# A change to a kernel

A Trainium2 kernel in raw Bass. Each change is traced through the code before it is run; then its result is given, and at the end why.

## The inputs

From the reference program:

~~~python
D_MODEL = 1024
BATCH = 1
SEQ = 512
DEPTH = 2
N_MEM = 256
HEAD_DIM = 64
MIX_WIDTH = 3 * D_MODEL // 4
MIX_HEADS = MIX_WIDTH // HEAD_DIM
MEM_HEADS = 4
MEM_WIDTH = MEM_HEADS * HEAD_DIM
NSA_KV_GROUPS = 4
NSA_GROUP_SIZE = MIX_HEADS // NSA_KV_GROUPS
KV_WIDTH = NSA_KV_GROUPS * HEAD_DIM
CMP_BLOCK = 32
CMP_STRIDE = 16
CMP_HIDDEN = 2 * HEAD_DIM
SEL_BLOCK = 64
SEL_TOPN = 16
WINDOW = 512
NSA_Q_BLOCK = 64
FORCE_SCORE = 1.0e4
NSA_IN = MIX_WIDTH + 6 * KV_WIDTH + 3 * MIX_HEADS + MEM_WIDTH
DECAY_LORA = 64
ICLR_LORA = 64
GATE_LORA = 160
RW_SHIFT = 3 * MIX_WIDTH + DECAY_LORA + ICLR_LORA + GATE_LORA
RW_IN = RW_SHIFT + MEM_WIDTH
GN_EPS = 64e-5
FFN_HIDDEN = -(-8 * D_MODEL // (3 * 256)) * 256
N_NSA = (DEPTH + 1) // 2
N_RWKV = DEPTH // 2
RMS_EPS = 1e-6
NEG_INF = -1e30
DEPTH_2 = 1
MEM_LEN = 256
D_MIX = D_MODEL
SSD_DIM = D_MIX // 2
SSD_HEAD_DIM = 64
SSD_HEADS = SSD_DIM // SSD_HEAD_DIM
SSD_GROUPS = 2
SSD_STATE = 64
CONV_K = 4
CHUNK = 128
SB_HEAD_DIM = 64
def setup_inputs(seed=0):
    out = dict(first_inputs(seed))
    for name, value in second_inputs(seed + 1).items():
        if name != "x":
            out[name + "_2"] = value
    return out
def setup_inputs(seed=0):
    import zlib
    import numpy as np
    out = dict(_drawn_inputs(seed))
    spreads = {}
    factors = {'norm_mem': 7.57,
     'rw_w2': 8.0,
     'rw_k_k': 2.924,
     'rw_lnx_b': 5.107,
     'norm_mix_g_2': 2.809,
     'conv_b_2': 4.397,
     'ssd_norm_g_2': 6.049,
     'sb_norm_g_2': 5.12,
     'norm_xa_g_2': 8.0,
     'norm_mem_g_2': 8.0,
     'norm_ff_g_2': 10.319,
     'final_g_2': 8.081}
    for name, (base, spread) in spreads.items():
        noise = np.random.default_rng([zlib.crc32(name.encode()), seed]).standard_normal(out[name].shape)
        drawn = base * np.exp(spread * noise) if base else spread * noise
        out[name] = __import__('jax').numpy.asarray(drawn.astype(out[name].dtype))
    for name, factor in factors.items():
        out[name] = (out[name] * factor).astype(out[name].dtype)
    return out
~~~

## The kernel

This version passes the check below. Parts that the changes do not touch are left out, as marked.

~~~python
import math
from contextlib import ExitStack
import numpy as np
import concourse.bass as bass
from concourse import mybir
F32 = mybir.dt.float32
F16 = mybir.dt.float16
BF16 = mybir.dt.bfloat16
ALU = mybir.AluOpType
ACT = mybir.ActivationFunctionType
AX = mybir.AxisListType
P = 128
D = 1024
KC = D // P
S = 512
TT = S // P
# ... lines 17 to 25 left out
NCMP = (S - CB) // CS + 1
# ... lines 27 to 35 left out
NCH = S // CH
JP = H1 // 2
SD = 512
SH = 8
# ... lines 40 to 72 left out
        self.n, self.bank, self.eng, self.order = n, n % NBANK, eng, order
        self.split = None
def block_stack(nc, a, out, upto=None):
    ctx = ExitStack()
    with ctx:
        def sb(name, shape, dt=F32):
            return ctx.enter_context(nc.sbuf_tensor(name, shape, dt))
        def sem(name):
            return ctx.enter_context(nc.semaphore(name))
        xT = sb("xT", [P, KC, S])
        h_hi = sb("h_hi", [P, KC, S], F16)
        h_lo = sb("h_lo", [P, KC, S], BF16)
# ... lines 85 to 88 left out
        arena = sb("arena", [P, 54 * S])
        ntmp = sb("ntmp", [P, 2, S])
        ident = sb("ident", [P, P])
        ones = sb("ones", [P, P])
# ... lines 93 to 95 left out
        dist = sb("dist", [P, S])
# ... lines 97 to 110 left out
        eps = sb("eps", [P, 6])
# ... lines 112 to 118 left out
        rsb = sb("rsb", [P, S])
        small = sb("small", [P, 6, 32])
        gates = small[:, :, :].rearrange("p a b -> p (a b)")[:, 0:TT * 36].rearrange("p (t n) -> p t n", t=TT)
        banks = ctx.enter_context(nc.psum_tensor("banks", [P, 8, S], F32))
        bank = [banks[:, i, :] for i in range(8)]
        def blk(first, n=1, width=S):
            v = arena[:, first * S:first * S + n * width]
            return v.rearrange("p (n w) -> p n w", n=n)
        def parts(first, n, width=S):
            m = n * width // 2
            return tuple(arena[:, first * S + i * m:first * S + (i + 1) * m].bitcast(dt)
# ... lines 130 to 235 left out
        sf_y = sem("sf_y")
# ... lines 237 to 243 left out
        sb_logits = sem("sb_logits")
# ... lines 245 to 249 left out
        sb_weight = sem("sb_weight")
        sb_pv = sem("sb_pv")
        sb_out = sem("sb_out")
# ... lines 253 to 266 left out
        tiles, order = [], {"v": 0, "a": 0}
# ... lines 268 to 326 left out
        def columns(w, c0, n, k=KC):
# ... lines 328 to 389 left out
        def deferred(src, dst, gain, accs, n=S, k=KC, eps_col=0, rows=None, colr=None, gains=None):
            dn = dict(bias=eps[:, eps_col:eps_col + 1],
                      src=src, dst=dst, gain=gain, accs=accs, n=n, k=k, eps=eps_col, rows=rows, colr=colr, gains=gains,
# ... lines 393 to 401 left out
        def feature_tile(w, c, width, h, eng, n=S, k=KC, m=P):
# ... lines 403 to 424 left out
        n1a = deferred(xT, hT, ("norm1", 0), [acc_a], rows=rsb[:, :], colr=rcol[:, 0:TT])
# ... lines 426 to 522 left out
        for c in range(6):
            ob = bank[6 + c % 2]
            heads = [6 * (c // 3) + c % 3, 6 * (c // 3) + 3 + c % 3]
            for i in QORDER:
                for kind, (kT_, v_) in enumerate(((ksT, vs), (kwT, vw))):
                    N = (i + 1) * P
                    dd = dist[:, (TT - 1 - i) * P:S]
# ... lines 530 to 592 left out
        pair_at = [NSET * M * i if i < FP - 1 else 48 * S for i in range(FP)]
# ... lines 594 to 601 left out
        rest_in = [[arena[:, b * S + i * M:b * S + (i + 1) * M].bitcast(dt) for b in (46, 47)] + [h_[:, k, :] for k in range(KC)]
                   for i, (dt, h_) in enumerate(((F16, h_hi), (BF16, h_lo)))]
        def swiglu(l):
            nm = deferred(xT, hF, ("norm2", l * KC), [acc_a], rows=rsb[:, :])
# ... lines 606 to 621 left out
        def out_pair(w_dram, pr):
# ... lines 623 to 625 left out
            return dict(n=pr, first=first(), ts=ts, ps=ps, banks=[b_[0], b_[3], b_[1], b_[2]])
# ... lines 627 to 631 left out
        n1b = deferred(xT, hT, ("norm1", KC), [acc_a], rows=rsb[:, :])
# ... lines 633 to 698 left out
        mix = [arena[:, b * S:(b + JP) * S].bitcast(dt).rearrange("p (k w) -> p k w", k=JP)[:, :, 0:S]
# ... lines 700 to 702 left out
        o_ = 36 * S
# ... lines 704 to 748 left out
            t, mm, v = token_tile(w, 0, M, mn2, range(2), "va"[b % 2])
            mem2_jobs.append((t, mm, vx[:, :, b * M:b * M + M], v, range(2)))
        ffn[1][2] += [out_pair(a["w_ffn_out"][1], pr) for pr in range(2, 4)]
        n1f = deferred(xT, hT, ("norm_mix_g_2", 0), [acc_a, acc_b], rows=r1row, colr=rcol[:, 0:TT], gains=("final_norm", 0))
        ffn[1].append(n1f)
        tz2 = blk(24, 2)
        zT, xbc, q2, k2, v2 = blk(0, 4), blk(4, 6), blk(10, 4), blk(14, 4), blk(18, 4)
        wi2 = a["w_in_2"][0]
        z_jobs, conv_jobs, qkv_jobs = [], [], []
        for b in range(2):
            w = columns(wi2, b * M, M)
            for c in range(2):
                t, mm, v = feature_tile(w, c * P, P, hT, "v")
                z_jobs.append((t, mm, zT[:, 2 * b + c, :], v))
        for b in range(3):
            w = columns(wi2, 512 + b * M, M)
            for c in range(2):
                t, mm, v = feature_tile(w, c * P, P, hT, "v")
                if not conv_jobs:
                    t.bank, v = 7, bank[7][:]
                    mm = [(v, mm[0][1])]
                conv_jobs.append((t, mm, xbc[:, 2 * b + c, :], v, 2 * b + c))
        w = columns(wi2, 1280, 8)
        dt_job = token_tile(w, 0, 8, hT, range(TT), "v")
        for c0, dst, sc in ((1288, q2, HD ** -0.5), (1800, k2, 1.0)):
            if dst is k2:
                xd_tiles = [tile("v") for _ in range(4)]
                bt_tile = tile("a")
                ac_tile = tile("v")
                gram_tiles = [tile("va"[i]) for i in range(2)]
            for b in range(2):
                w = columns(wi2, c0 + b * M, M)
                for c in range(2):
                    t, mm, v = feature_tile(w, c * P, P, hT, "v")
                    qkv_jobs.append((t, mm, dst[:, 2 * b + c, :], v, sc))
        for b in range(2):
            w = columns(wi2, 2312 + b * M, M)
            for i in range(2):
                t, mm, v = token_tile(w, 0, M, hT, range(2 * i, 2 * i + 2), "va"[i % 2])
                qkv_jobs.append((t, mm, v2[:, 2 * i:2 * i + 2, b * M:b * M + M], v, range(2 * i, 2 * i + 2)))
        XD, Btok = blk(24, 4), blk(28)[:, 0, :]
        half_blocks = [second[i // 3][:, i % 3 * S:i % 3 * S + S] for i in range(6)]
        half_blocks += [t_[:, 6:8, :].rearrange("p k s -> p (k s)").bitcast(F32) for t_ in (h_hi, h_lo)]
        SEG, MM_, ER, CT = (half_blocks[2 * i:2 * i + 2] for i in range(4))
        XDD = blk(22)[:, 0, :]
        GR = [blk(i)[:, 0, :] for i in (23, 53)]
        SST = state[:, 0:4, :]
        yS = xbc
        nssd = dict(j="ssd", c=0, k=4, sem=ssd_low)
        NP = SH // 2
        unit_pair = lambda u: (u // 4, 3 - u % 4)
        wide = lambda first, u: blk(first, 5)[:, :, :].rearrange("p a w -> p (a w)")[
            :, (0, 2, 6, 12)[u % 4] * P:(0, 2, 6, 12)[u % 4] * P + 2 * (u % 4 + 1) * P].rearrange("p (w n) -> p w n", w=2)
# ... lines 802 to 810 stand in the diff
        tzo = blk(48, 2)
        n2b = deferred(xT, hF, ("norm_xa_g_2", 0), [acc_a], eps_col=1, rows=rsb[:, :])
        qx = blk(0, 4)
        xq_jobs = []
        for b in range(2):
            w = columns(a["w_xq_2"][0], b * M, M)
            for c in range(2):
                t, mm, v = feature_tile(w, c * P, P, hF, "v")
                xq_jobs.append((t, mm, qx[:, 2 * b + c, :], v, P ** -0.5))
        att_stage["xa"] = [len(groups)]
        for h in range(XH):
            ob = bank[6 + h % 2]
            for i2 in range(2):
                group((8, 10, 12, 20), (14, 16, 18), N=M, gates=None, first=None, ob=(i2 == 0), copy_v=False,
                      units=[dict(slope=1.0, q=qx[:, h, i * P:i * P + P], k=kxT[:, h, :], D=zeros[:, :], o=ob[:, i * P:i * P + P],
                                  start=True, v=[vx[:, t, h * P:h * P + P] for t in range(2)])
                             for i in (2 * i2, 2 * i2 + 1)],
                      evac=(ob, h) if i2 == 1 else None)
        att_stage["xa"].append(len(groups))
        first_banks("xa")
        wxo_jobs = residual(a["w_xo_2"][0], hT, 4)
        n2c = deferred(xT, hF, ("norm_ff_g_2", 0), [acc_a], eps_col=1, rows=rsb[:, :])
        ff1_jobs = []
        for b in range(16):
            w = columns(a["w_ff1_2"][0], b * M, M)
            for c in range(2):
                t, mm, v = feature_tile(w, c * P, P, hF, "v")
                ff1_jobs.append((t, mm, 2 * b + c, v))
        NREST = FFT - FT
        ff_pairs = []
        for pr in range(4):
            wf2 = a["w_ff2_2"][0]
            ts = [tile("v") for _ in range(2)]
            ps = [(summed_panel(min(4, FP - k0), woven_rows(wf2, pr, k0, min(4, FP - k0))), k0, min(4, FP - k0)) for k0 in range(0, FP, 4)]
            rest = [(columns(wf2[(FT + k0) * P:(FT + k0 + 5) * P, :], pr * M, M, 5), k0, 5) for k0 in range(0, NREST, 5)]
            b_ = [6, 7, 4, 5] if pr % 2 else [(ts[0].n + i) % NBANK for i in range(4)]
            ff_pairs.append(dict(n=pr, first=first(), ts=ts, ps=ps, rest=rest, banks=[b_[0], b_[3], b_[1], b_[2]]))
        yT = blk(36, 8)
        n2f = deferred(xT, (yT,), ("final_g_2", 0), [acc_a], eps_col=1, colr=rcol[:, 0:TT])
        out_sb = blk(0, 4, D)
        out_tiles = [(tile("va"[i // TT]), i % TT, i // TT) for i in range(2 * TT)]
        for (t, _, _), b in zip(out_tiles[TT:], (4, 6, 7, out_tiles[0][0].bank)):
            t.bank = b
        own_bank = [nsa_q[NBANK][0], conv_jobs[0][0]]
        for i, t in enumerate(mem2_tiles):
            t.bank = 4 + i
            own_bank.append(t)
        own_bank += upper
        for jobs in (rw_jobs, z_jobs, mem2_jobs, out_tiles):
            own_bank += [j[0] for j in jobs[0:NBANK]]
        nread = 0
        for jobs, pairs in ((ffn[0][1], ffn[0][2]), (ffn[1][1], ffn[1][2])):
            for st in [j[3] for j in jobs if j[3] is not None]:
# ... lines 864 to 914 left out
            def link(ins):
                n[0] += 1
                ins.then_inc(s_, 1)
                eng.wait_ge(s_, n[0])
# ... lines 919 to 945 left out
        def _(pool):
# ... lines 947 to 959 left out
            link(ms(ones[:], 1.0))
            link(ms(nones[:], -1.0))
            for i, e in enumerate((EPS1, EPS2, EPS_GN, 1.0, 1e-24, -1e-24)):
                link(ms(eps[:, i:i + 1], e))
# ... lines 964 to 982 left out
            for n, (t, _, dst, _, c) in enumerate(cmp_jobs):
                pool.wait_ge(evac_v, t.order + 1)
                p0 = POS + n // 2 * CS
                for hf in range(2):
                    s_, nb = slice(hf * HD, hf * HD + HD), S // CS - hf
# ... lines 988 to 1011 left out
            link(nc.gpsimd.iota(dist[:], pattern=[[1, S]], base=-(S - P), channel_multiplier=-1,
                                allow_small_or_imprecise_dtypes=True))
            link(aff(out=dist[:], in_=dist[:], compare_op=ALU.is_ge, fill=NEG, base=S - P, pattern=[[-1, S]],
# ... lines 1015 to 1033 left out
            link(ms(keep[:, 0:S:CH], 0.0))
# ... lines 1035 to 1086 left out
            pool.wait_ge(sf_y, TT)
            for k in range(4):
                nc.gpsimd.tensor_tensor(yS[:, k, :], yS[:, k, :], zT[:, k, :], ALU.mult).then_inc(ssd_gated, 1)
            pool.wait_ge(ssd_gated, 4)
            pool.wait_ge(ssd_root, 1)
            for k in range(4):
                nc.gpsimd.tensor_tensor(zT[:, k, :], yS[:, k, :], rsb[:, :], ALU.mult).then_inc(ssd_scaled, 1)
# ... lines 1094 to 1099 left out
        def _(pe):
# ... lines 1101 to 1131 left out
            def row_sums(dn):
                pe.wait_ge(d_sum, dn["a0"] + (dn["k"] - 1) * len(dn["accs"]))
                for i, acc in enumerate(dn["accs"]):
                    if dn["rows"] is not None:
                        last = mm(bank[(4, 6)[i]][:, 0:dn["n"]], ones[:], acc, start=True, stop=True)
                    if dn["colr"] is not None:
                        for tt in range(dn["n"] // P):
                            c = 8 * i + tt
                            last = mm(bank[5][:, c:c + 1], acc[:, tt * P:tt * P + P], ones[:, 0:1], start=True, stop=True)
# ... lines 1141 to 1176 left out
            def products_of(pr, l, before, root_of=None):
                    ts, ps, (x0, x1, x2, x3) = pr["ts"], pr["ps"], pr["banks"]
# ... lines 1179 to 1265 left out
                            last = nc.tensor.transpose(bank[4 + w][:, t * P:t * P + P], g["P"][w][:, t * P:t * P + P], ident[:])
# ... lines 1267 to 1450 left out
                        last = nc.tensor.transpose(bank[6][:, w * M + t * P:w * M + t * P + P], g["P"][w][:, t * P:t * P + P], ident[:])
# ... lines 1452 to 1507 left out
            AR = arena[:, 0:24 * S].rearrange("p (w j t) -> p w j t", w=4, j=6)
# ... lines 1509 to 1613 left out
                    last = mm(v, p[0], p[1], start=False, stop=(i == 3 * JP - 1), skip_group_check=True)
                last.then_inc(acc_full, 1)
            gemm(wo_jobs[1][EARLY:])
            swiglu_pe(ffn[1])
            read_out(pe, ffn[1][2][2]["ts"][0:1])
            gemm_ahead(z_jobs[0:3], n1f)
            gemm(z_jobs[3:], None, n1f)
            gemm(conv_jobs)
            gemm([dt_job])
            def ssd_tokens():
                pe.wait_ge(conv_a, 12)
                for c, t in enumerate(xd_tiles):
                    turned(t, [(bank[t.bank][:, k * P:k * P + P], xbc[:, k, c * P:c * P + P]) for k in range(4)])
                turned(bt_tile, [(bank[bt_tile.bank][:, c * P:c * P + P], xbc[:, 4, c * P:c * P + P]) for c in range(4)])
                pe.wait_ge(sd_v, 1)
                opened(ac_tile)
                mm(bank[ac_tile.bank][:, 0:32], triu[:], small[:, 1, :], start=True, stop=True)
                mm(bank[ac_tile.bank][:, 32:64], ones[:], small[:, 1, :], start=True, stop=True).then_inc(acc_full, 1)
                for g, t in enumerate(gram_tiles):
                    opened(t)
                    for c in range(TT):
                        cs = slice(c * P, c * P + P)
                        last = mm(bank[t.bank][:, cs], xbc[sides[g], 4, cs], xbc[sides[g], 5, cs], start=True, stop=True)
                    last.then_inc(acc_full, 1)
            def ssd_rows(H):
                c, g = divmod(H, 2)
                if H:
                    pe.wait_ge(sc_seg, H)
                for h in range(4):
                    k = c * 8 + 4 * g + h
                    last = mm(bank[0][:, h * P:h * P + P], small[:, 1, k:k + 1].broadcast_to([P, P]), triu[:], start=True, stop=True)
                last.then_inc(sc_rows, 1)
            def ssd_out(c):
                pe.wait_ge(sc_m, 2 * c + 2)
                pe.wait_ge(ssd_ct, 2 * c + 2)
                if c:
                    pe.wait_ge(sf_y, c)
                    pe.wait_ge(sf_s, c)
                yo = lambda h: bank[1 + h // 4][sides[h % 2], (h // 2 % 2) * P:(h // 2 % 2) * P + P]
                for h in range(SH):
                    last = mm(yo(h), XD[:, c, h * HD:h * HD + HD], MM_[h // 4][:, (h % 4) * P:(h % 4) * P + P],
                              start=(h % 4 < 2), stop=(c == 0), skip_group_check=True)
                for h in (0, 5, 2, 7, 4, 1, 6, 3) if c else ():
                    gs = slice(h // 4 * HD, h // 4 * HD + HD)
                    last = mm(yo(h), SST[gs, h % 4, :], CT[c % 2][gs, (h % 4) * P:(h % 4) * P + P], start=False, stop=True,
                              skip_group_check=True)
                if c + 1 < TT:
                    pe.wait_ge(ssd_xdd, c + 1)
                    for g in range(SG):
                        last = mm(bank[2][g * HD:g * HD + HD, 256:512], Btok[:, c * P + g * HD:c * P + g * HD + HD],
                                  XDD[:, g * 256:g * 256 + 256], start=True, stop=True)
                last.then_inc(sf_ty, 1)
            def logits(u):
# ... lines 1667 to 1674 stand in the diff
                    last = mm(Zv(u)[:, w, :], k2[sides[w], p, js * P:js * P + P], q2[sides[w], p, js * P:S], start=True, stop=True)
                last.then_inc(sb_logits, 1)
            def later(u):
                p, js = unit_pair(u)
                pe.wait_ge(sb_soft, u + 1)
                more = dict(start=False, stop=False, skip_group_check=True)
                for w in range(2):
                    mm(Zv(u)[:, w, 0:P], ident16, hide16, **more)
                for jj in range(js + 1, 4):
                    for w in range(2):
                        mm(Zv(u)[:, w, (jj - js) * P:], nones[:], SPv(u - (jj - js))[:, w, :], **more)
                more["stop"] = True
                for w in range(2):
                    last = mm(Zv(u)[:, w, :], ntril, SPv(u)[:, w, :], **more)
                last.then_inc(sb_sums, 1)
            def sb_values(p):
                pe.wait_ge(sb_weight, 4 * p + 4)
                if p:
                    pe.wait_ge(sb_out, p)
                for js in range(4):
                    for w in range(2):
                        h = 2 * p + w
                        last = mm(bank[value_bank(p)][sides[w], js * P:S], v2[:, js, h * HD:h * HD + HD], WTv(4 * p + 3 - js)[:, w, :],
                                  start=(js == 0), stop=(js == 3))
                last.then_inc(sb_pv, 1)
            def first_logits():
                read_out(pe, jobs_of(qkv_jobs[0:-4]))
                for u in range(2):
                    logits(u)
            gemm(qkv_jobs, then={3: ssd_tokens, len(qkv_jobs) - 2: first_logits})
            read_out(pe, xd_tiles + [bt_tile, ac_tile])
            read_out(pe, jobs_of(qkv_jobs[0:-1]))
            pe.wait_ge(consts, 4)
            ssd_rows(0)
            later(0)
            read_out(pe, jobs_of(qkv_jobs[-1:]))
            ssd_rows(1)
            for u in range(1, 4 * NP):
                if 1 < u < 2 * TT - 1:
                    ssd_rows(u + 1)
                if u in (3, 5, 7, 9):
                    ssd_out((u - 3) // 2)
                if u % 4 == 1 and u >= 5:
                    sb_values(u // 4 - 1)
                if u < DEEP:
# ... lines 1720 to 1729 stand in the diff
                    last.then_inc(ssd_sum, 1)
            pe.wait_ge(ssd_root, 1)
            pe.wait_ge(sf_y, TT)
            pe.wait_ge(sb_out, NP - 1)
            pe.wait_ge(sb_weight, 4 * NP - 1)
            gemm(wout_jobs[0], nssd, then={0: lambda: sb_values(NP - 1)})
            gemm(wout_jobs[1], nsb, nsb)
            def xa_scores():
                read_out(pe, jobs_of(xq_jobs[0:1]))
                for g in groups[att_stage["xa"][0]:att_stage["xa"][0] + AHEAD_SCORES]:
                    scores(g)
            gemm(xq_jobs, n2b, n2b, then={2: xa_scores})
            read_out(pe, jobs_of(xq_jobs))
            attention("xa", AHEAD_SCORES, [lambda: None] + [lambda n=n: begun(wxo_jobs[n], "xa", 6, nout[0] - 2) for n in range(NBANK)])
            pe.wait_ge(att_out, nout[0])
            for j in wxo_jobs[0:NBANK]:
                finished(j, 6)
            gemm(wxo_jobs[NBANK:])
            gemm(ff1_jobs, n2c, n2c)
            for pr in ff_pairs:
                if pr["n"] >= 2:
                    read_out(pe, ff_pairs[pr["n"] - 2]["ts"][0:2])
                products_of(pr, 2, NBANK if pr["n"] == 0 else None)
            read_out(pe, ff_pairs[2]["ts"][0:2])
            def turned_out(t, tt, kh):
                pe.wait_ge(d_hi, n2f["c"] + 4 * kh + 4)
                for k in range(4):
                    last = nc.tensor.transpose(bank[t.bank][:, k * P:k * P + P], yT[:, kh * 4 + k, tt * P:tt * P + P], ident[:])
                last.then_inc(acc_full, 1)
            for t, tt, kh in out_tiles[0:TT]:
                opened(t)
                turned_out(t, tt, kh)
            for t, tt, kh in out_tiles[TT:-1]:
                turned_out(t, tt, kh)
            row_sums(n2f)
            read_out(pe, [out_tiles[0][0]])
            turned_out(*out_tiles[-1])
        @block.scalar
        def _(act):
            A = nc.scalar.activation
            link = chained(act, chain_a)
            at = [0]
            def split_to(m):
                while at[0] <= m:
                    w = splits[at[0]]
                    raw, hi, _ = w["flat"]
                    if w["sums"] is None:
                        act.wait_ge(landed[w["slot"]], w["level"])
                    else:
                        act.wait_ge(w_sum, w["nsum"] + (1 if w["sums"] == "first" else 3))
                    if w["opens"] and w["unit"]["n"] >= NSPLIT:
                        act.wait_ge(*units[w["unit"]["n"] - NSPLIT]["read"])
                    A(hi, raw, ACT.Copy).then_inc(split_hi, 1)
                    at[0] += 1
            def tile_in(t):
# ... lines 1785 to 1806 left out
            def root(dn):
# ... lines 1808 to 1814 left out
                for dst, src in pieces:
                    last = A(dst, src, ACT.Ln, scale=sc, bias=dn["bias"])
# ... lines 1817 to 1846 left out
            def plain(jobs, then={}, n0=0):
                nlist = n0
                for i, (t, _, dst, v, sc) in enumerate(jobs):
# ... lines 1850 to 1854 left out
                    elif t.eng == "a":
# ... lines 1856 to 1858 left out
            def probs(g):
# ... lines 1860 to 1862 left out
                for w in range(2):
                    act.wait_ge(att_max, 2 * n + w + 1)
                    last = A(g["P"][w][:, 0:g["N"]], g["s"][w][:, 0:g["N"]], ACT.Exp, scale=-1.0,
                             bias=g["st"][:, 0, w:w + 1], accum_out=g["st"][:, 2, w:w + 1])
# ... lines 1867 to 1963 left out
            def swiglu_act(f, jw):
# ... lines 1965 to 2014 left out
                for pr in pairs:
# ... lines 2016 to 2034 left out
                    A(pair_t[:, 0:2, :], sets(bank[pr["banks"][0]][:]), ACT.Copy).then_inc(first_copied, 1)
# ... lines 2036 to 2052 left out
            def lora_hidden():
# ... lines 2054 to 2060 left out
                for v in low_:
                    last = A(v, v, ACT.Ln, bias=eps[0:v.shape[0], 3:4])
# ... lines 2063 to 2066 left out
            def lora(j):
                t, to = rp_tiles[j], (bonT[:, j, :], bT[:, j, :])
                for i, (n, c0) in enumerate((("w", 0), ("a", 6))):
                    tile_in(t[n])
                    A(to[i], bank[t[n].bank][:], ACT.Exp, scale=-1.0, bias=ncols[:, c0 + j:c0 + j + 1]).then_inc(evac_a, 1)
                copy_out(t["g"], gT[:, j, :], bank[t["g"].bank][:])
                act.wait_ge(evac_a, t["a"].order + 1)
                for v in to:
                    last = A(v, v, ACT.Ln, bias=eps[:, 3:4])
# ... lines 2076 to 2085 left out
            def mem_probs(g):
# ... lines 2087 to 2089 left out
                for w in range(2):
                    act.wait_ge(att_max, 2 * n + w + 1)
                    last = A(g["P"][w], g["s"][w], ACT.Exp, scale=-1.0,
                             bias=g["st"][:, 0, w:w + 1], accum_out=g["st"][:, 2, w:w + 1])
# ... lines 2094 to 2099 left out
            def rp_guard(j):
                t = rp_tiles[j]["n"]
                tile_in(t)
                A(tmp[j][0], bank[t.bank][:], ACT.Relu, bias=eps[:, 5:6]).then_inc(evac_a, 1)
            def rp_factors(j):
                t2_, t3_, t4_, t5_, t6_ = tmp[j]
                act.wait_ge(evac_a, rp_tiles[j]["n"].order + 1)
                link(A(t2_, t2_, ACT.Ln, bias=eps[:, 4:5]))
                act.wait_ge(rp_sigma, j + 1)
                A(t3_, bT[:, j, :], ACT.Identity, scale=col("rw_k_a", j), bias=omu[:, 21 + j:22 + j])
# ... lines 2110 to 2151 left out
            def gn_logs(d):
                act.wait_ge(gn_sum, d + 1)
                A(chunk(bT, d), jn(bank[7][:, 0:384]), ACT.Ln, scale=1.0 / HD, bias=eps[:, 2:3]).then_inc(gn_log, 1)
# ... lines 2155 to 2160 left out
            for c in range(NCH + 1):
# ... lines 2162 to 2176 left out
                for l in range(1, 6):
# ... lines 2178 to 2185 left out
                    elif l == 1:
                        gn_logs(c - 1)
                    elif l == 2:
# ... lines 2189 to 2201 left out
            link(A(acc_b, acc_b, ACT.Ln, scale=1.0 / D, bias=eps[:, 1:2]))
            link(A(rcol[:, 4:8], rcol[:, 4:8], ACT.Ln, scale=1.0 / D, bias=eps[:, 1:2]))
# ... lines 2204 to 2211 left out
            for n, (t, _, dst, v, c) in enumerate(conv_jobs):
                split_to(splits_until(t.split + AHEAD, t.split))
                act.wait_ge(evac_v, t.order + 1)
                A(dst, tz2[:, n % 2, :], ACT.Identity, scale=col("conv_w_2", 18 + c), bias=col("conv_b_2", c)).then_inc(conv_a, 1)
# ... lines 2216 to 2220 left out
            def ssd_steps():
                A(bcast[:, 44:52], bcast[:, 44:52], ACT.Exp)
                act.wait_ge(gates_ready, 2)
                link(A(small[:, 2, :], small[:, 2, :], ACT.Exp))
                A(small[:, 2, :], small[:, 2, :], ACT.Ln, bias=eps[:, 3:4]).then_inc(sd_a, 1)
            def ssd_tokens():
                copy_out(bt_tile, Btok, bank[bt_tile.bank][:])
                copy_out(gram_tiles[1], GR[1], bank[gram_tiles[1].bank][:])
            def ssd_decays():
                act.wait_ge(sd_v, 2)
                A(small[:, 3:5, :], small[:, 3:5, :], ACT.Exp).then_inc(sd_a, 1)
            def soft(u):
                act.wait_ge(sb_min, u + 1)
                A(SPv(u), SPv(u), ACT.Exp).then_inc(sb_exp, 1)
                act.wait_ge(sb_exp, u + 1)
                A(SPv(u), SPv(u), ACT.Ln, bias=eps[:, 3:4]).then_inc(sb_ln, 1)
            def ssd_er(H):
                act.wait_ge(sc_rows, H + 1)
                if H >= 2:
                    act.wait_ge(ssd_ct, H - 1)
                A(ER[H % 2], bank[0], ACT.Exp).then_inc(sc_er, 1)
            def ssd_e(H):
                c, g = divmod(H, 2)
                act.wait_ge(sc_seg, H + 1)
                for h in range(4):
                    k = c * 8 + 4 * g + h
                    v = SEG[g][:, h * P:h * P + P]
                    last = A(v, v, ACT.Exp, bias=small[:, 5, k:k + 1])
                last.then_inc(sc_e, 1)
            def weights(u):
                act.wait_ge(sb_sums, u + 1)
                if u >= 8:
                    act.wait_ge(sb_pv, u // 4 - 1)
                A(WTv(u), Zv(u), ACT.Exp).then_inc(sb_weight, 1)
            def first_soft():
                for u in range(2):
                    soft(u)
            plain(qkv_jobs, {0: ssd_steps, 3: ssd_tokens, 4: ssd_decays, len(qkv_jobs) - 2: first_soft})
            m0 = wout_jobs[0][0][0].split
            ssd_er(0)
            weights(0)
            ssd_er(1)
            ssd_e(0)
            for u in range(1, 4 * NP):
                if u + 1 < 2 * TT:
                    ssd_er(u + 1)
                if u < 2 * TT:
                    ssd_e(u)
                if u in (3, 5, 7):
                    split_to(splits_until(m0 + (u - 3) // 2, m0))
                if u in (11, 12):
                    for k in range(2 * (u - 11), 2 * (u - 11) + 2):
                        act.wait_ge(ssd_gated, k + 1)
                        A(zT[:, k, :], yS[:, k, :], ACT.Square).then_inc(ssd_sq, 1)
                if u == 13:
                    act.wait_ge(ssd_sum, 1)
                    link(A(rsb[:, :], bank[0], ACT.Ln, scale=1.0 / SD, bias=eps[:, 1:2]))
                    A(rsb[:, :], rsb[:, :], ACT.Exp, scale=-0.5).then_inc(ssd_root, 1)
                if u in (10, 14):
                    k = (u - 10) // 4
                    if k == 0:
                        act.wait_ge(sf_ty, TT)
                    act.wait_ge(sb_out, k + 1)
                    high(nsb, k)
# ... lines 2285 to 2297 stand in the diff
            act.wait_ge(sb_out, NP)
            high(nsb, 3)
            square(nsb, 3)
            for t, _, _, _ in wout_jobs[0]:
                split_to(splits_until(t.split + AHEAD, t.split))
            root(nsb).then_inc(d_root, 1)
            prepare(n2b, added(wout_jobs[1]))
            root(n2b).then_inc(d_root, 1)
            plain(xq_jobs)
            attention("xa")
            prepare(n2c, added(wxo_jobs))
            root(n2c).then_inc(d_root, 1)
            for n, (t, _, j, v) in enumerate(ff1_jobs):
                split_to(splits_until(t.split + AHEAD, t.split))
                if n % 2 == 0 and 0 < n <= FT:
                    pair_high(2, n // 2 - 1)
                if n > FT:
                    hidden(n - FT - 1)
            hidden(NREST - 1)
            split_to(ff_ends[0])
            def ff_normed(pr):
                for k in (2 * pr["n"], 2 * pr["n"] + 1):
                    act.wait_ge(evac_v, pr["ts"][k % 2].order + 1)
                    high(n2f, k)
                    square(n2f, k)
            for pr in ff_pairs:
                for i in range(5):
                    split_to(ff_next(pr, i))
                    if i == 1 and pr["n"]:
                        ff_normed(ff_pairs[pr["n"] - 1])
                    if i == 2:
                        if pr["n"]:
                            act.wait_ge(evac_v, ff_pairs[pr["n"] - 1]["ts"][1].order + 1)
                        act.wait_ge(first_done, pr["first"])
                        A(last_t[:, 0:2, :], sets(bank[pr["banks"][0]][:]), ACT.Copy).then_inc(first_copied, 1)
            ff_normed(ff_pairs[3])
            root(n2f).then_inc(d_root, 1)
            act.wait_ge(d_root, n2f["r"] + 1)
            for t, tt, kh in out_tiles:
                if t.eng == "a":
                    tile_in(t)
                    A(out_sb[:, tt, kh * 512:kh * 512 + 512], bank[t.bank][:], ACT.Identity,
                      scale=rcol[:, tt:tt + 1]).then_inc(evac_a, 1)
        @block.vector
        def _(dve):
            V = nc.vector
            link = chained(dve, chain_v)
            at = [0]
            def split_to(m):
                while at[0] <= m:
                    w = splits[at[0]]
                    raw, hi, lo_ = w["flat"]
                    if w["sums"] == "first":
# ... lines 2351 to 2381 left out
            def plain(jobs, rows=rsb[:, :], c0=0, then={}, n0=0):
                back = None
                for i, (t, _, dst, v, sc) in enumerate(jobs):
# ... lines 2385 to 2394 left out
                    elif t.eng == "v":
# ... lines 2396 to 2504 left out
            for n, (t, _, dst, v, c) in enumerate(cmp_jobs):
                split_to(splits_until(t.split + AHEAD, t.split))
                tile_in(t)
                for g in range(2):
                    gs = slice(g * HD, g * HD + HD)
                    V.scalar_tensor_tensor(dst[0:HD, 2 * c + g, :], v[gs, :], 1.0 / HS, rsb[gs, :], ALU.mult, ALU.mult)
                    last = V.scalar_tensor_tensor(dst[HD:P, 2 * c + g, 0:S - CS], v[gs, CS:S], 1.0 / HS, rsb[gs, CS:S],
# ... lines 2512 to 2615 left out
            def block_gate(st, gate):
# ... lines 2617 to 2627 left out
                V.scalar_tensor_tensor(gate, gate, 1.0 / HS, rsb[:, :], ALU.mult, ALU.mult).then_inc(evac_v, 1)
# ... lines 2629 to 2631 left out
            def pair_added(l, pr):
                k = 2 * pr["n"]
                ts, (x0, x1, x2, x3) = pr["ts"], [sets(bank[b_][:]) for b_ in pr["banks"]]
# ... lines 2635 to 2647 left out
            def swiglu_dve(f):
                nm, jobs, pairs, l, then = f
                for g_, u_, e_, st, w in jobs:
# ... lines 2651 to 2659 left out
                    else:
                        V.scalar_tensor_tensor(gate_b[e_ % 2], g_[2], 1.0 / HS, rsb[:, :], ALU.mult, ALU.mult).then_inc(evac_v, 1)
                    if hf and i:
                        pair_low(l, i - 1)
                    if st is not None:
                        V.scalar_tensor_tensor(sets(up_b[e_ % 2]), term_t[:, 1:4:2, :], -PROD_SCALE / HS, sets(rsb[:, :]),
                                               ALU.mult, ALU.mult).then_inc(evac_v, 1)
                    else:
                        dve.wait_ge(acc_full, u_[0].n + 1)
                        V.scalar_tensor_tensor(up_b[e_ % 2], u_[2], PROD_SCALE / HS, rsb[:, :], ALU.mult, ALU.mult).then_inc(evac_v, 1)
# ... lines 2670 to 2723 left out
            def mix_shifted(n):
                _, _, dst, _, j, m = shift_jobs[n]
                dve.wait_ge(shifted, n + 1)
                V.scalar_tensor_tensor(dst[:, 1:S], tzr[0:m, n % 2, 0:S - 1], MUC(j)[0:m], dst[:, 1:S],
# ... lines 2728 to 2739 left out
                V.tensor_scalar(g["P"][0], g["P"][0], st[:, 3, 0:1], None, ALU.mult).then_inc(att_weight, 1)
# ... lines 2741 to 2760 left out
            def rp_rest(j):
# ... lines 2762 to 2767 left out
                V.tensor_copy(pc[:, j, :], t5_[:, CH - 1:S:CH])
# ... lines 2769 to 2799 left out
            for i, (t, _, dst, v, j, m) in enumerate(rw_jobs):
# ... lines 2801 to 2804 left out
                if j is None:
                    V.scalar_tensor_tensor(dst, v, m / HS, rsb[:, :], ALU.mult, ALU.mult).then_inc(evac_v, 1)
                else:
                    if n >= 2:
                        dve.wait_ge(mixed, n - 1)
                    V.scalar_tensor_tensor(tzr[0:m, n % 2, :], v, 1.0 / HS, rsb[0:m, :], ALU.mult, ALU.mult).then_inc(evac_v, 1)
# ... lines 2811 to 2940 left out
            V.tensor_tensor(rsb[:, :], r1row, acc_b, ALU.mult)
# ... lines 2942 to 2945 left out
            def conv_taps(n):
# ... lines 2947 to 2949 left out
                for s_ in (1, 2):
                    link(V.scalar_tensor_tensor(dst[:, s_:S], v[:, 0:S - s_], col("conv_w_2", 6 * (3 - s_) + c), dst[:, s_:S],
                                                ALU.mult, ALU.add))
                V.scalar_tensor_tensor(dst[:, 3:S], v[:, 0:S - 3], col("conv_w_2", c), dst[:, 3:S],
                                       ALU.mult, ALU.add).then_inc(conv_v, 1)
            for n, (t, _, dst, v) in enumerate(z_jobs):
# ... lines 2956 to 2958 left out
                V.scalar_tensor_tensor(tz2[:, n % 2, :], v, 1.0 / HS, rsb[:, :], ALU.mult, ALU.mult).then_inc(evac_v, 1)
                V.scalar_tensor_tensor(xT[:, 4 + n, :], xT[:, 4 + n, :], col("final_norm", 4 + n), r1row, ALU.mult, ALU.mult)
            for n, (t, _, dst, v, c) in enumerate(conv_jobs):
# ... lines 2962 to 2966 left out
                V.scalar_tensor_tensor(tz2[:, n % 2, :], v, 1.0 / HS, rsb[:, :], ALU.mult, ALU.mult).then_inc(evac_v, 1)
# ... lines 2968 to 3005 left out
                V.tensor_tensor(q4(SEG[H % 2]), q4(bank[0]), hide_gt.unsqueeze(1).broadcast_to([P, 4, P]), ALU.add).then_inc(sc_seg, 1)
            def ssd_m(H):
                c, g = divmod(H, 2)
                dve.wait_ge(sc_e, H + 1)
                if H == 0:
                    read_out(dve, gram_tiles)
                if c:
                    dve.wait_ge(sf_ty, c)
                V.tensor_tensor(q4(MM_[g]), q4(SEG[g]), GR[g][:, c * P:c * P + P].unsqueeze(1).broadcast_to([P, 4, P]),
                                ALU.mult).then_inc(sc_m, 1)
            def ssd_finish(c):
                cs = slice(c * P, c * P + P)
                dve.wait_ge(sf_ty, c + 1)
                for k in range(4):
                    last = V.scalar_tensor_tensor(yS[:, k, cs], xbc[:, k, cs], dskip[:, k:k + 1], bank[1 + k // 2][:, (k % 2) * P:(k % 2) * P + P],
                                                  ALU.mult, ALU.add)
                last.then_inc(sf_y, 1)
            def ssd_state(c):
                dve.wait_ge(sf_ty, c + 1)
                for g in range(2):
                    gs = slice(g * HD, g * HD + HD)
                    pv_ = bank[2][gs, 256:512].rearrange("p (h d) -> p h d", h=4)
                    cd = small[gs, 4, c * 8 + 4 * g:c * 8 + 4 * g + 4].unsqueeze(2).broadcast_to([HD, 4, HD])
                    if c == 0:
                        last = V.tensor_copy(SST[gs], pv_)
                    else:
                        link(V.tensor_tensor(SST[gs], SST[gs], cd, ALU.mult))
                        last = V.tensor_tensor(SST[gs], SST[gs], pv_, ALU.add)
                last.then_inc(sf_s, 1)
            def bounded(u):
                dve.wait_ge(sb_logits, u + 1)
                if u >= 8:
                    dve.wait_ge(sb_sums, 4 * (u // 4 - 1))
                V.tensor_scalar(SPv(u), Zv(u), 80.0, None, ALU.min).then_inc(sb_min, 1)
            def softened(u):
                dve.wait_ge(sb_ln, u + 1)
                link(V.tensor_tensor(SPv(u), SPv(u), Zv(u), ALU.max))
                dg = SPv(u)[:, :, 0:P]
                V.tensor_tensor(dg, dg, triu_s.unsqueeze(1).broadcast_to([P, 2, P]), ALU.mult).then_inc(sb_soft, 1)
            def first_softened():
                dve.wait_ge(sd_a, 2)
                dve.wait_ge(consts, 4)
                bounded(0)
                bounded(1)
                softened(0)
            plain(qkv_jobs, then={0: ssd_steps, 3: ssd_tokens, len(qkv_jobs) - 2: first_softened})
            m0 = wout_jobs[0][0][0].split
            ssd_seg(0)
            ssd_seg(1)
            for u in range(1, 4 * NP):
                if u <= DEEP:
                    softened(u)
                if 1 <= u <= 2 * TT:
# ... lines 3059 to 3068 stand in the diff
                    ssd_finish((u - 3) // 2)
                if u in (3, 5, 7):
# ... lines 3071 to 3077 stand in the diff
                    low(nsb, (u - 11) // 4)
            for k in range(4):
                dve.wait_ge(ssd_cast, k + 1)
                V.scalar_tensor_tensor(h_lo[:, k, :], zT[:, k, :], col("ssd_norm_g_2", k), h_hi[:, k, :],
                                       ALU.mult, ALU.subtract).then_inc(ssd_low, 1)
            dve.wait_ge(sb_pv, NP)
            V.tensor_copy(yB[:, 3, :], bank[value_bank(NP - 1)]).then_inc(sb_out, 1)
            low(nsb, 2)
            low(nsb, 3)
            if upto == "sb":
                return
            for t, _, k, v in wout_jobs[0]:
                tile_in(t)
                V.tensor_tensor(xT[:, k, :], xT[:, k, :], v, ALU.add).then_inc(evac_v, 1)
            dve.wait_ge(d_root, nsb["r"] + 1)
            for n, (t, _, k, v) in enumerate(wout_jobs[1]):
                tile_in(t)
                if n >= 2:
                    dve.wait_ge(evac_v, wout_jobs[1][n - 2][0].order + 1)
                link(V.scalar_tensor_tensor(tzo[:, n % 2, :], v, 1.0 / HS, rsb[:, :], ALU.mult, ALU.mult))
                V.tensor_tensor(xT[:, k, :], xT[:, k, :], tzo[:, n % 2, :], ALU.add).then_inc(evac_v, 1)
                if k:
                    low(n2b, k - 1)
            low(n2b, KC - 1)
            m = xq_jobs[0][0].split
            split_to(splits_until(m + AHEAD, m))
            dve.wait_ge(d_root, n2b["r"] + 1)
            plain(xq_jobs, then={2: lambda: [shape(g) for g in groups[att_stage["xa"][0]:att_stage["xa"][0] + AHEAD_SCORES]]})
            attention("xa", AHEAD_SCORES)
            add_residual(wxo_jobs, n2c)
            for n, (t, _, j, v) in enumerate(ff1_jobs):
                tile_in(t)
                if n == 0:
                    dve.wait_ge(d_root, n2c["r"] + 1)
                i, hf = divmod(j, 2)
                if 2 <= j < FT + 2:
                    dve.wait_ge(q_prod, 2 * FT + j - 1)
                elif j >= FT + 2:
                    dve.wait_ge(hid_f32, j - FT - 1)
                V.scalar_tensor_tensor(gate_b[hf], v, FF_SCALE / HS, rsb[:, :], ALU.mult, ALU.mult).then_inc(evac_v, 1)
                if hf and 1 <= i <= FP:
                    pair_low(2, i - 1)
                if j > FT:
                    hidden(j - FT - 1)
                dve.wait_ge(evac_v, t.order + 1)
                if j < FT:
                    if i >= 2:
                        dve.wait_ge(q_lo, 2 * FP + i - 1)
                    g_ = sets(gate_b[hf])
                    V.scalar_tensor_tensor(QB[i % 2][:, 1:3, :] if hf else QB[i % 2][:, 0:8:7, :], g_, 0.0, g_, ALU.max,
                                           ALU.mult).then_inc(q_prod, 1)
                    if hf:
                        pair_mixed(2, i)
# ... lines 3131 to 3136 left out
            for pr in ff_pairs:
                k, ts, (x0, x1, x2, x3) = 2 * pr["n"], pr["ts"], [sets(bank[b_][:]) for b_ in pr["banks"]]
# ... lines 3139 to 3163 left out
_OUT = (1, S, D)
# ... lines 3165 to 3177 left out
~~~

## The check

Each version is built for the chip and then run in the instruction-level simulator with its race detector on. The run must end, and the outputs must be finite and agree with the reference within bounds. A version can fail by a data race, a semaphore race, a deadlock, NaN or inf, wrong values, a read of memory that it has not written, or a refusal by the build. The simulator fills memory that was never written with NaN and refuses most reads of bytes that still belong to an earlier tile.

## Change 1, to the kernel above

~~~diff
--- before.py
+++ after.py
@@ -802,9 +802,10 @@
         SPv = lambda u: wide((29, 34)[u // 4 % 2], u)
         WTv = lambda u: wide((39, 48)[u // 4 % 2], u)
         DEEP = 11
-        z_banks = [(4, 6)[u % 2] if u < DEEP else (1, 6, 4)[(u - DEEP) % 3] for u in range(4 * NP)]
-        Zv = lambda u: banks[:, z_banks[u]:z_banks[u] + 2, (3 - u % 4) * P:S]
-        value_bank = lambda p: 3 if p < NP - 1 else 4
+        z_banks = [(4, 6)[u % 2] if u < DEEP else (0, 2, 3, 6, 4)[u - DEEP] for u in range(4 * NP)]
+        Zv = lambda u: (bank[z_banks[u]][:, 0:2 * (u % 4 + 1) * P].rearrange("p (w n) -> p w n", w=2) if u in (12, 13)
+                        else banks[:, z_banks[u]:z_banks[u] + 2, (3 - u % 4) * P:S])
+        value_bank = lambda p: (3, 3, 1, 4)[p]
         yB = q2
         nsb = deferred(yB, (h_hi[:, 4:8, :], h_lo[:, 4:8, :]), ("sb_norm_g_2", 0), [blk(53)[:, 0, :]], k=4, eps_col=1, rows=rsb[:, :])
         wout_jobs = [residual(a["w_out_2"][0][hf * SD:hf * SD + SD, :], [x[:, 4 * hf:4 * hf + 4, :] for x in hT], 4) for hf in range(2)]
@@ -1667,8 +1668,12 @@
                 p, js = unit_pair(u)
                 if u == DEEP:
                     pe.wait_ge(sf_y, TT)
-                elif u > DEEP:
-                    pe.wait_ge(sb_weight, u - 2)
+                elif u == 12:
+                    pe.wait_ge(sf_y, TT)
+                elif u == 13:
+                    pe.wait_ge(sb_out, 2)
+                elif u > 13:
+                    pe.wait_ge(sb_weight, u - 4)
                 elif u >= 2:
                     pe.wait_ge(sb_weight, u - 1)
                 for w in range(2):
@@ -1720,10 +1725,14 @@
                     logits(u + 1)
                 if u == 1:
                     ssd_rows(2)
+                if u == DEEP - 1:
+                    logits(12)
+                    logits(13)
                 later(u)
-                if DEEP - 1 <= u < 4 * NP - 2:
-                    logits(u + 2)
+                if u in (DEEP - 1, DEEP):
+                    logits(u + 4)
                 if u == 12:
+                    pe.wait_ge(sb_weight, DEEP + 1)
                     for k in range(4):
                         pe.wait_ge(ssd_sq, k + 1)
                         last = mm(bank[0], ones[:], zT[:, k, :], start=(k == 0), stop=(k == 3))
@@ -2285,13 +2294,13 @@
                     square(nsb, k)
                 if u < DEEP:
                     soft(u + 1)
-                if u == 15:
-                    for k in range(4):
+                if DEEP - 1 <= u < 4 * NP - 2:
+                    soft(u + 2)
+                if u >= 14:
+                    for k in range(2 * (u - 14), 2 * (u - 14) + 2):
                         act.wait_ge(ssd_scaled, k + 1)
                         A(h_hi[:, k, :], zT[:, k, :], ACT.Identity, scale=col("ssd_norm_g_2", k)).then_inc(ssd_cast, 1)
                 weights(u)
-                if DEEP - 1 <= u < 4 * NP - 2:
-                    soft(u + 2)
             act.wait_ge(sb_out, 3)
             high(nsb, 2)
             square(nsb, 2)
@@ -3059,10 +3068,10 @@
                     ssd_m(u - 1)
                 if u < DEEP:
                     bounded(u + 1)
+                if DEEP - 1 <= u < 4 * NP - 2:
+                    bounded(u + 2)
                 if DEEP <= u < 4 * NP - 1:
                     softened(u + 1)
-                if DEEP - 1 <= u < 4 * NP - 2:
-                    bounded(u + 2)
                 if u + 1 < 2 * TT:
                     ssd_seg(u + 1)
                 if u in (3, 5, 7, 9):
@@ -3071,7 +3080,7 @@
                     ssd_state((u - 3) // 2)
                 if u % 4 == 1 and u >= 5:
                     dve.wait_ge(sb_pv, u // 4)
-                    V.tensor_copy(yB[:, u // 4 - 1, :], bank[3]).then_inc(sb_out, 1)
+                    V.tensor_copy(yB[:, u // 4 - 1, :], bank[value_bank(u // 4 - 1)]).then_inc(sb_out, 1)
                 if u in (4, 6, 8):
                     split_to(splits_until(m0 + (u - 4) // 2, m0))
                 if u in (11, 15):
~~~

### Trace

**1. The diff, hunk by hunk.**
- 802: `z_banks` for units 11..15 becomes 0, 2, 3, 6, 4. `Zv` packs both w halves into one bank for u = 12 and 13. `value_bank` becomes 3, 3, 1, 4.
- 1667: PE waits in `logits`: 11 and 12 on `sf_y`, 13 on `sb_out` 2, 14 and 15 on `sb_weight` 10 and 11.
- 1720: PE issues logits(12) and (13) before later(10), then 14 and 15 after later(10) and later(11). A wait on `sb_weight` 12 comes before the `bank[0]` sum.
- 2285: ACT moves soft(u+2) before weights(u) and splits the `ssd_cast` writes over u = 14 and 15.
- 3059: DVE issues bounded(u+2) before softened(u+1).
- 3071: the yB copy reads `bank[value_bank(...)]`.

**2. Shapes of the new views.**
u=11: u%4=3, banks 0 and 1, columns 0:512. u=12: bank 2, columns 0:256, halves of 128. u=13: bank 3, columns 0:512, halves of 256. u=14: banks 6 and 7, columns 128:512. u=15: banks 4 and 5, columns 0:512. `SPv` and `WTv` give [P, 2, (u%4+1)·128], which matches. Each matmul output stays within one bank.

**3. Is each bank free when its logits are written?**
- Bank 1 (u=11) and bank 2 (u=12): the last `yo` groups are read by ssd_finish(3), which raises `sf_y` to 4. The state columns 256:512 of bank 2 are last read by ssd_state(2) at DVE u=7, earlier on the same queue.
- Bank 0 (u=11): ssd_out(3) had waited on `sc_m` 8 and `ssd_ct` 8. The first follows `sc_e` 8 and so `sc_seg` 8. The line that raises `ssd_ct` is left out; the passing code has no reader of bank 0 later than ssd_seg(7) until the sum.
- Bank 3 (u=13): sb_values(1) at PE u=9 is copied out at DVE u=9, raising `sb_out` to 2, the value waited for.
- Banks 6 and 7 (u=14): previous user is unit 9, and weights(9) raises `sb_weight` to 10.
- Banks 4 and 5 (u=15): previous user is unit 10, and `sb_weight` 11 covers it.

**4. Reuse after the logits.**
The sum into `bank[0]` at u=12 follows `pe.wait_ge(sb_weight, DEEP + 1)` = 12, which means weights(11) has read banks 0 and 1. sb_values(2) at PE u=13 writes bank 1 after `sb_weight` 12. DVE copies bank 1 at u=13 after `sb_pv` 3. sb_values(3) writes bank 4 after `sb_weight` 16, so Z15 has been read. The wout gemm starts after `sb_weight` 15, `sb_out` 3 and `ssd_root` 1, so units 12, 13 and 14, bank 0 and bank 1 are finished.

**5. Can the new order deadlock?**
- PE u=10: logits 11, 12, 13, then later(10), which needs `sb_soft` 11.
- DVE u=10: softened(10), bounded(11), bounded(12). The last needs `sb_logits` 13, issued before later(10).
- ACT u=10: soft(11), soft(12), which needs `sb_min` 13, then weights(10), which needs `sb_sums` 11. No cycle.
- logits(14) comes after later(10) and needs weights(9), which depends on later(9) and not on later(10).
- u=11: DVE runs softened(11), bounded(13), softened(12). ACT runs soft(13), then weights(11). PE later(11) needs `sb_soft` 12, then logits(15) needs weights(10).
- u=12: bounded(14) needs `sb_logits` 15. The PE sum needs weights(11) and four squares, which ACT issues at u=11 and 12 before weights(12).
- u=13: ACT soft(15) needs bounded(15), which needs `sb_logits` 16, issued at PE u=11. DVE then waits for `sb_pv` 3, and sb_values(2) needs only `sb_weight` 12 and `sb_out` 2.
The chain moves.

**6. SBUF slots.**
bounded(12) reuses the `SPv` slot of units 4..7 and waits for `sb_sums` 8, when later(7) has finished. weights(12) reuses the `WTv` slot of unit 4 after `sb_pv` 2. The early cast writes `h_hi[:, 0:2]` after `ssd_scaled`, and `high(nsb, ...)` uses chunks 4:8. Both are separate from each other, and DVE still waits for `ssd_cast`.

**7. Do two halves in one bank keep their accumulation state?**
`logits` issues, for w = 0 and then w = 1, `mm(Zv(u)[:, w, :], ..., start=True, stop=True)`. For u=12 both go to bank 2: w=0 to columns 0:128, w=1 to columns 128:256. The output covers all 128 partitions, so all four quadrants.
The Trainium skill's PSUM page states that a matmul with `first_mm` clears the written bits of the whole 2 KiB bank on the quadrants it writes, while leaving the data. The w=1 matmul therefore leaves w=0's logits in place with their bits clear, and sets bits only for columns 128:256.

**8. Does anything add onto w=0 afterwards?**
`later(u)` uses `more = dict(start=False, stop=False, skip_group_check=True)`. Its first write is `mm(Zv(u)[:, w, 0:P], ident16, hide16, **more)`. For u=12, w=0 the bits are clear, so the mask overwrites the logits. The `ntril` product then adds to the mask. WT(12) for w=0 becomes exp(mask − sums), without the logit term.
For u=13 (p=3, js=2) w=0 is columns 0:256 of bank 3 and w=1 is 256:512. The mask overwrites columns 0:128, and the jj=3 product with `nones` overwrites columns 128:256. All logits of that half vanish too.
In the old layout each w had its own bank, so no second start touched it. `ssd_out` handles the `yo` products that share a bank with `start=(h % 4 < 2)`, giving one start per bank and side among them. `logits` has no such condition. The body of `mm` is left out, but it is given its start flag explicitly.

**9. Does another step hide it?**
`bounded` and `softened` read the intact data before `later`, so SP is right and only the weights are wrong. Head 6 (p=3, w=0) gets wrong weights for key blocks 3 and 2, affecting query tokens 256..511. They enter `yB[:, 3, :]`, its RMS norm with a gain scaled by 5.12, and the residual. Each weight is off by a factor exp(−logit). The values stay finite, since the mask and sums are still negative.

**10. Weighing.**
Bank reuse, slots and queue order close on the printed waits. The lost logits of w=0 at units 12 and 13 occur on every schedule and raise no error by themselves. The forecast is a finished run with finite but wrong outputs.

Verdict before the run: it gives wrong values (chance of passing: 4 in 100).

### Result

The version failed with a data race.

~~~text
PsumBankConflict: PSUM bank conflict (core 0): PE WRITE(banks) and the earlier PE WRITE(banks) both use PSUM bank 2, partitions 0-31, and nothing orders them: the earlier instruction is PE instruction #11232 and engine PE is only synchronized with PE instructions through #11223. PSUM collision: two Tensor Engine matmuls from different row tiles (stationary operands at SBUF partitions 0 and 64, tiling mode 64x128) write the same PSUM bank quadrant (partitions 0-127 and 0-127) without ordering. The PE array runs different row tiles of one tiling mode concurrently; on trn2 this is NRT error 1004 (PSUM_COLLISION) at 4 or more fp32 columns per matmul and silently wrong sums at 1-2 columns.
Prior Instruction I-14001 :  PE Matmult wait:S[sf_y]>=4 out=[dt.float32@banks_set+1024:[[4096, 128], [1, 128]]] in=[dt.float32@arena_set+7040:[[27648, 64], [1, 128]], dt.float32@arena_set+9088:[[27648, 64], [1, 128]]] start_tensor_calc=True stop_tensor_calc=True tile_size=(64, 128) tile_position=(0, 0) 
Current Instruction I-14002 :  PE Matmult out=[dt.float32@banks_set+1152:[[4096, 128], [1, 128]]] in=[dt.float32@arena_set+1776512:[[27648, 64], [1, 128]], dt.float32@arena_set+1778560:[[27648, 64], [1, 128]]] start_tensor_calc=True stop_tensor_calc=True tile_size=(64, 128) tile_position=(64, 0)  update:S[sb_logits]++1
~~~

## Trying a fix

The message names two PE matmuls of `logits(12)`. I-14001 is w=0: its stationary operand starts at partition 0 and it writes bank 2 from byte 1024 of the view. I-14002 is w=1: partition 64, offset 1152, with `sb_logits`. The changed `Zv` puts both halves of units 12 and 13 in one bank, and nothing waits between the row tiles. Unit 13 repeats this in bank 3. The second `start=True` also clears the first half's written bits, as steps 7 and 8 found, so `later` would overwrite its logits. The repair tried here supplies completion of w=0 before w=1 and one start per bank. The loop in `logits` serves both units; a separate semaphore keeps the counts of `sb_logits` intact and the packed layout stays. The offsets 1024 and 1152 count fp32 elements, not bytes: bank 2 starts at 2 * 512.

~~~diff
--- before.py
+++ after.py
@@ -243,4 +243,5 @@
         conv_v = sem("conv_v")
         sb_logits = sem("sb_logits")
+        sb_half = sem("sb_half")
         sb_sums = sem("sb_sums")
         sb_min = sem("sb_min")
@@ -1678,5 +1679,11 @@
                     pe.wait_ge(sb_weight, u - 1)
                 for w in range(2):
-                    last = mm(Zv(u)[:, w, :], k2[sides[w], p, js * P:js * P + P], q2[sides[w], p, js * P:S], start=True, stop=True)
+                    behind = w == 1 and u in (12, 13)
+                    if behind:
+                        pe.wait_ge(sb_half, u - 11)
+                    last = mm(Zv(u)[:, w, :], k2[sides[w], p, js * P:js * P + P], q2[sides[w], p, js * P:S],
+                              start=not behind, stop=True, skip_group_check=behind)
+                    if w == 0 and u in (12, 13):
+                        last.then_inc(sb_half, 1)
                 last.then_inc(sb_logits, 1)
             def later(u):
~~~

The first half completes before the other row tile writes its bank, with counts 1 and 2 on `sb_half`. Its start clears the whole bank, so the second half without start overwrites, and both halves then hold set bits for `later`. The wait depends only on an earlier PE matmul and adds no cycle. One semaphore is added. The remaining risk is a left-out line, such as the signature of `mm` or a reader of bank 0. Chance of passing: 85 in 100.

The patched version passed the check.

The pass confirms that the wait on `sb_half` orders the row tiles at units 12 and 13; the start condition was not run alone, and the patched version was not run on a chip. The patch cures the fault and keeps the packed layout, giving up the overlap of the two halves. The cause's "from byte 1024 of the view" is wrong: it is element 1024, as its last sentence says.

## Why change 1 failed

By the message and the Trainium skill's PSUM page, matmuls of different row tiles of one tiling mode may not write one bank × quadrant unordered, and disjoint columns do not help. Before the change `Zv` gave each w its own bank. A chip would be harmed: that page reports measured error 1004 for such writes at 4 or more fp32 columns, and each output here has at least 128.

The trace in hindsight. Step 7 found that "both go to bank 2" and asked only about written bits. It never compared the two matmuls' row tiles, although `k2[sides[w], ...]` in `logits` shows different 64-partition halves with no wait between them.

The printed code keeps row tiles apart elsewhere: `ssd_out` pairs `SST[gs, ...]`, with `gs` from h // 4, with `bank[1 + h // 4]`, and each `gram_tiles[g]` takes one side. Step 2's check that outputs fit one bank could not show this. Step 10 is right that the lost logits raise no error by themselves, but its forecast of a finished run is false: the simulator stops the run at the collision.

The second fault, in steps 7 and 8, follows from the PSUM page's zero-region rule but was not run alone. The patched version does not have it, because w = 1 of units 12 and 13 no longer starts a group: it overwrites where the start of w = 0 left the bits clear, and sets them.

To carry over. When a change packs the outputs of several matmuls into one PSUM bank, compare the start partitions of their contraction operands: different row tiles of one tiling mode that write the same 32-partition quadrant need separate banks or an ordering, even at disjoint columns. Check the written bits as a second question.
